# A change to a kernel

A Trainium2 kernel in raw Bass. Each change is traced through the code before it is run; then its result is given, and at the end why.

## The inputs

From the reference program:

~~~python
D_MODEL = 1024
BATCH = 1
SEQ = 256
DEPTH = 2
HEAD_DIM = 64
GDN_WIDTH = 3 * D_MODEL // 8
CONV_WIDTH = D_MODEL // 4
FOX_WIDTH = D_MODEL - GDN_WIDTH - CONV_WIDTH
MIX_WIDTH = GDN_WIDTH + CONV_WIDTH + FOX_WIDTH
GDN_HEADS = GDN_WIDTH // HEAD_DIM
FOX_HEADS = FOX_WIDTH // HEAD_DIM
GDN_SHORT_CONV = 4
GDN_CHUNK = 64
CONV_KERNEL = 31
FOX_BLOCK = 128
FFN_DENSE = ((8 * D_MODEL // 3 + 127) // 128) * 128
N_EXPERTS = 8
TOP_K = 2
FFN_EXPERT = 7 * D_MODEL // 2
MOE_BLOCK = 128
N_DENSE = (DEPTH + 1) // 2
N_MOE = DEPTH // 2
DEEPNORM_ALPHA = (2 * DEPTH) ** 0.25
DEEPNORM_BETA = (8 * DEPTH) ** -0.25
LN_EPS = 1e-5
NORM_EPS = 1e-6
IN_SIZES = (GDN_WIDTH, GDN_WIDTH, GDN_WIDTH, GDN_HEADS, GDN_HEADS, GDN_WIDTH,
            2 * CONV_WIDTH,
            FOX_WIDTH, FOX_WIDTH, FOX_WIDTH, FOX_HEADS)
IN_COLS = sum(IN_SIZES)
DEPTH_2 = 1
CHUNK = 64
Q_BLOCK = 128
A_HEADS = 8
A_HEAD_DIM = 64
A_WIDTH = A_HEADS * A_HEAD_DIM
IDX_HEADS = 4
IDX_DIM = 64
TOPK_MAX = 256
def setup_inputs(seed=0):
    out = dict(first_inputs(seed))
    for name, value in second_inputs(seed + 1).items():
        if name != "x":
            out[name + "_2"] = value
    return out
def setup_inputs(seed=0):
    import zlib
    import numpy as np
    out = dict(_drawn_inputs(seed))
    spreads = {}
    factors = {'gdn_norm_w': 3.026,
     'cnv_dw_b': 3.656,
     'cnv_ln_g': 3.473,
     'cnv_ln_b': 7.7,
     'ffn1_norm_2': 4.639,
     'mix_norm_2': 3.427,
     'a_q_gain_2': 8.0,
     'a_k_gain_2': 8.0,
     'ssm_lambda_re_2': 64.0,
     'ssm_lambda_im_2': 27.8,
     'ssm_log_dt_2': 30.232,
     'ssm_b_re_2': 39.816,
     'ssm_b_im_2': 40.448,
     'ssm_c_re_2': 40.36,
     'ssm_c_im_2': 39.4,
     'mem_norm_2': 8.0,
     'm_q_gain_2': 8.0,
     'm_k_gain_2': 8.0,
     'ffn2_norm_2': 7.118,
     'final_norm_2': 7.762,
     'rel_bias_2': 4.414}
    for name, (base, spread) in spreads.items():
        noise = np.random.default_rng([zlib.crc32(name.encode()), seed]).standard_normal(out[name].shape)
        drawn = base * np.exp(spread * noise) if base else spread * noise
        out[name] = jnp.asarray(drawn.astype(out[name].dtype))
    for name, factor in factors.items():
        out[name] = (out[name] * factor).astype(out[name].dtype)
    return out
~~~

## The kernel

This version passes the check below. Parts that the changes do not touch are left out, as marked.

~~~python
from contextlib import ExitStack
import numpy as np
import concourse.bass as bass
from concourse import mybir
F32 = mybir.dt.float32
F32R = mybir.dt.float32r
I32 = mybir.dt.int32
ALU = mybir.AluOpType
ACT = mybir.ActivationFunctionType
AX_X = mybir.AxisListType.X
P = 128
D = 1024
T = 256
TT = T // P
DT = D // P
DEPTH = 2
ALPHA = float((2 * DEPTH) ** 0.25)
LN_EPS, NORM_EPS = 1e-5, 1e-6
HD = 64
GW, CW, XW = 384, 256, 384
H = GW // HD
HP = H // 2
# ... lines 23 to 29 left out
C_QKV, C_DECAY, C_GATE = 0, 1152, 1164
C_GLUA, C_GLUB, C_FQ, C_FV, IN_COLS = 1548, 1804, 2060, 2828, 3218
PROJ = [(C_DECAY, 198, "tokA"), (C_FV, 195, "tokC"), (C_FV + 195, 195, "tokC")]
# ... lines 33 to 41 left out
LEVELS = 6
NEG = -1.0e30
HEADS1 = DEPTH * H
AH, IH, MH = 8, 4, 4
# ... lines 46 to 98 left out
    at, out = 0, {}
# ... lines 100 to 113 left out
        self.eng, self.sem, self.n = eng, sem, 0
    def do(self, ins):
        self.n += 1
        ins.then_inc(self.sem, 1)
    def settle(self):
        self.eng.wait_ge(self.sem, self.n)
class Ring:
    def __init__(self, data, loaded, used, hi_done, lo_done, shift=0):
        self.data, self.loaded, self.used, self.shift = data, loaded, used, shift
        self.hi_done, self.lo_done = hi_done, lo_done
        self.before = None
# ... lines 125 to 162 left out
def two_block_kernel(nc, a, out):
    CO, CONST_W = constant_offsets()
    with ExitStack() as ctx:
# ... lines 166 to 179 left out
        def sem(name):
            if name not in S:
                S[name] = ctx.enter_context(nc.semaphore(name))
            return S[name]
        bank = [ctx.enter_context(nc.psum_tensor(f"bank{i}", [P, 512], F32)) for i in range(8)]
        def bk(i, *dims):
            n = int(np.prod(dims))
            v = bank[i][:, 0:n]
            if len(dims) == 2:
                v = v.rearrange("p (a b) -> p a b", a=dims[0])
            if len(dims) == 3:
                v = v.rearrange("p (a b c) -> p a b c", a=dims[0], b=dims[1])
            return v
        consts = sb("consts_sb", [P, CONST_W])
        def const(name, k=0, w=None):
            o, width = CO[name]
            w = w or width
            return consts[:, o + k * w:o + (k + 1) * w]
        ident, ones, half = const("ident"), const("ones"), const("half")
# ... lines 199 to 207 left out
        cln = sb("cln", [P, DEPTH, 2, CW])
# ... lines 209 to 213 left out
        arena = sb("arena", [P, ARENA])
        class Area:
            def __init__(self, at=0):
                self.at = at
            def __call__(self, *dims):
                n = int(np.prod(dims))
                v = arena[:, self.at:self.at + n]
                self.at += n
                if self.at > ARENA:
                    raise ValueError(self.at)
                names = "abcd"[:len(dims)]
                if len(dims) > 1:
                    v = v.rearrange("p (" + " ".join(names) + ") -> p " + " ".join(names),
                                    **{k: d for k, d in zip(names[:-1], dims[:-1])})
                return v
# ... lines 229 to 240 left out
        ar = Area()
        mixed = ar(TT, D)
        tokA, tokC = ar(TT, 396), ar(TT, 390)
        at_qkv_raw = ar.at
        qkv_raw = ar(9, 3 + T)
        qkv = ar(9, T)
        fqk = ar(6, T)
        uraw = ar(2, TAPS - 1 + T)
        sigb = ar(2, T)
        uconv = sigb
        at_gm = ar.at
        GM, GU = ar(TT, H, P), ar(TT, H, P)
        X, Y = GM, GU
# ... lines 254 to 265 stand in the diff
        sq = Zs
        rn = Cl[0].rearrange("p a b c -> p (a b c)").rearrange("p (a b) -> p a b", a=6)
        def ffn_buffers(which, at, silu):
            ar = Area(at)
            return (silu, ar(2, TT, FC), split_parts(f"hT_hi{which}", "arena", ar.at, 2, 2, T),
                    split_parts(f"hT_lo{which}", "arena", ar.at + 4 * T, 2, 2, T))
        ar = Area()
# ... lines 273 to 287 left out
        ss12, rr12 = sm(TT * H), sm(TT * H)
        bst, mv, std, rstd = sm(TT, 2, 6), sm(TT, 2), sm(TT), sm(TT)
        fneg, fsum, frec = sm(H, TT), sm(H, TT), sm(H, TT)
# ... lines 291 to 296 left out
        ar = Area()
# ... lines 298 to 304 left out
        bias = ar(AH, 3 * P)
# ... lines 306 to 320 left out
        over = Area(at_q)
# ... lines 322 to 345 left out
        def bc(ap, axis, n):
            v = ap.unsqueeze(axis)
            shape = list(v.shape)
            shape[axis] = n
            return v.broadcast_to(shape)
# ... lines 351 to 361 left out
        def pick(h):
            return slice(HD * (h % 2), HD * (h % 2) + HD)
        proj_on_act = [m for m in range(len(PROJ)) if m != GLUA_LOAD]
        def act_proj(l, m):
            return l * len(proj_on_act) + proj_on_act.index(m) + 1
# ... lines 367 to 458 left out
        def _(pool):
# ... lines 460 to 467 left out
            def mixer(l):
                pool.wait_ge(sem("logs_ready"), l + 1)
                for j in range(TT):
                    nc.gpsimd.tensor_tensor(four(GM[:, j]), bc(bc(const("gt64"), 1, HP), 1, 2), bc4(gs[:, j, 0:H], P), ALU.mult).then_inc(sem("masked_logs"), 1)
                    nc.gpsimd.tensor_tensor(four(GU[:, j]), bc(bc(const("le64"), 1, HP), 1, 2), bc4(gs[:, j, 0:H], P), ALU.mult).then_inc(sem("masked_logs"), 1)
                for j in range(TT):
                    nc.gpsimd.tensor_tensor(GF[:, j], bc(const("gt256", j, T), 1, H), bc(gs[:, j, H:2 * H], 2, T), ALU.mult).then_inc(sem("masked_forget"), 1)
                for j in range(TT):
                    pool.wait_ge(sem("gdn_act"), 12 * l + 1 + 2 * (j + 1))
                    nc.gpsimd.tensor_tensor(four(Dm[:, j]), four(Dm[:, j]), bc4(beta[:, j], P), ALU.mult).then_inc(sem("decay_beta"), 1)
                for j in range(TT):
                    pool.wait_ge(sem("gdn_act"), 12 * l + 5 + 2 * (j + 1))
                    nc.gpsimd.tensor_tensor(DTm[:, j], DTm[:, j], bc(const("le64"), 1, H), ALU.mult).then_inc(sem("decay_causal"), 1)
                for n in range(LEVELS):
                    for j in range(TT):
                        if n == 0:
                            pool.wait_ge(sem("lower_ready"), l * 4 + 2 * (j + 1))
                        if n >= 2:
                            pool.wait_ge(sem("inv_z"), l * 24 + (n - 2) * 4 + 4)
                        if n == 2:
                            pool.wait_ge(sem("inv_upd"), l * 24 + 4)
                        nc.gpsimd.tensor_tensor(Cl[n % 2][:, j], Lm[:, j], bc(const("lvl", n, P), 1, H), ALU.mult).then_inc(sem("coupling"), 1)
# ... lines 490 to 496 left out
            def states_parameters():
                g, tt = nc.gpsimd, nc.gpsimd.tensor_tensor
                pool.wait_ge(sem("params2_loaded"), 16 * 16)
                g.tensor_copy(relb_bc[0:32], bc(relb[0:32, :], 2, P)).then_inc(sem("pool_stage"), 1)
# ... lines 501 to 557 left out
            nc.gpsimd.tensor_copy(prow2[R2_LDT:R2_LDT + NS, :].rearrange("j (q p) -> j q p", q=2), bc(log_dt[0:NS, :], 2, HD)).then_inc(sem("dt_spread"), 1)
# ... lines 559 to 590 left out
            for j, (o, w) in enumerate(((0, P), (P, T))):
                first = 255 - P * j
                src = bass.AP(tensor=toep.tensor, offset=first, ap=[[511, P], [P * 512, AH], [1, w]])
                pool.dma_start(bias[:, :, o:o + w], src).then_inc(sem("bias_loaded"), 16)
            pool.wait_ge(sem("bias_loaded"), 32)
            pool.wait_ge(sem("dve_stage"), stage("keys_chosen"))
            for h in range(AH):
                nc.gpsimd.tensor_tensor(bias[:, h, :], bias[:, h, :], score, ALU.add).then_inc(sem("bias_ready"), 1)
# ... lines 599 to 601 left out
        def _(pe):
# ... lines 603 to 616 left out
            def mixer(l):
# ... lines 618 to 622 left out
                for m, (c, w, kind) in enumerate(PROJ):
                    ring.arrived(pe, n0 + m)
                    if m >= 4:
                        if m - 4 == GLUA_LOAD:
                            pe.wait_ge(sem("glu_ready"), l + 1)
                        else:
                            pe.wait_ge(sem("proj_act"), act_proj(l, m - 4))
# ... lines 630 to 653 left out
                for m in range(8):
                    j, hb, tr = m % 4 // 2, m % 2, m // 4
                    if m >= 3:
                        pe.wait_ge(sem("gdn_act"), 12 * l + m - 2)
                    src = (GU if tr else GM)[:, j, 3 * hb:3 * hb + 3, :].rearrange("p a b -> p (a b)")
                    mm(bk(4 + (m + 1) % 4, 384), const("gt64") if tr else const("le64"), src, start=True, stop=True).then_inc(sem("gdn_psum"), 1)
                for m in range(3):
# ... lines 661 to 666 stand in the diff
                for m, (t0, j) in enumerate([(3, 0), (3, 1), (6, 0), (6, 1)]):
# ... lines 668 to 674 stand in the diff
                        pe.wait_ge(sem("kv_scaled"), 6 * l + (2, 4, 5, 6)[m % 4])
                    for t in range(3):
                        h = 2 * t + hb
                        i = mm(bk(m % 4 + (0 if tr else 4), 3, P)[:, t], qkv[pick(h), 3 + h // 2, P * j:P * j + P],
                               qkv[pick(h), (0 if tr else 3) + h // 2, P * j:P * j + P], start=True, stop=True)
                    i.then_inc(sem("kk_psum"), 1)
                for n in range(LEVELS):
                    for g in range(4):
                        j, hb = g // 2, g % 2
# ... lines 684 to 691 left out
                        i.then_inc(sem("inv_z"), 1)
                    if n == 0:
                        continue
                    for g in range(4):
                        j, hb = g // 2, g % 2
                        pe.wait_ge(sem("inv_zs"), 4 * (5 * l + n - 1) + g + 1)
# ... lines 698 to 702 left out
                        for t in range(3):
                            h = 3 * hb + t
                            i = mm(bk(5 + 2 * (g % 2), 3, P)[:, t], X[:, j, h], Zs[:, j, h], start=True, stop=True)
                        i.then_inc(sem("inv_xy"), 1)
                pe.wait_ge(sem("inv_upd"), 4 * 6 * (l + 1))
                pe.wait_ge(sem("kv_scaled"), 6 * (l + 1))
                for j in range(TT):
                    for h in range(H):
                        i = mm(bk(j, H, HD)[:, h], Y[:, j, slot(h)], vb[:, j, HD * h:HD * h + HD], start=True, stop=True)
                    i.then_inc(sem("uw_psum"), 1)
                    for h in range(H):
# ... lines 714 to 719 stand in the diff
                    if n:
                        pe.wait_ge(sem("o_ready"), 4 * l + n)
                    for h in range(H):
                        i = mm(bk(4 + h % 2, HP, HD)[r, h // 2], wT[pick(h), j, h // 2, r], S_st[pick(h), h // 2, :], start=True, stop=True)
                    i.then_inc(sem("ws_psum"), 1)
                    for h in range(H):
                        mm(bk(2 + h % 2, HP, HD)[r, h // 2], qkv[pick(h), h // 2, P * j + CHUNK * (n % 2):P * j + CHUNK * (n % 2) + CHUNK], S_st[pick(h), h // 2, :], start=True, stop=True)
                    pe.wait_ge(sem("vnew_ready"), 2 * (4 * l + n + 1))
                    for h in range(H):
                        i = mm(bk(6, HP, HD)[pick(h), h // 2], kend[r, j, HD * h:HD * h + HD], u_sb[r, j, HD * h:HD * h + HD], start=True, stop=True)
                    i.then_inc(sem("supd_psum"), 1)
# ... lines 731 to 778 stand in the diff
                    n = n0 + len(PROJ) + m
                    ring.arrived(pe, n)
                    wt = ring.slot(n).rearrange("p (k c) -> p k c", k=DT)
                    for j in range(TT):
                        for k in range(DT):
# ... lines 784 to 837 left out
            def moe():
# ... lines 839 to 848 left out
                mm(bank[5][:, 2 * E:3 * E], ones, sel[:, 1], start=False, stop=True).then_inc(sem("pe_stage"), 1)
# ... lines 850 to 886 left out
            def prepare():
                pe.wait_ge(sem("params2_loaded"), 16 * 16)
                pe.wait_ge(sem("dt_spread"), 1)
                nc.tensor.transpose(bank[4][:, 0:ROWS2], prow2[0:ROWS2, :], ident[0:ROWS2, 0:ROWS2]).then_inc(sem("pcol_psum"), 1)
            def prepare_more():
# ... lines 892 to 902 left out
                for h in range(AH):
                    if h >= 2:
                        pe.wait_ge(sem("toep_act"), h - 1)
                    mm(bank[5 + h % 2][:, :], relb_bc[0:32, h, :], const("hot")[0:32, :], start=True, stop=True).then_inc(sem("toep_psum"), 1)
# ... lines 907 to 913 left out
            def branches():
# ... lines 915 to 949 left out
                for h in range(IH):
                    q = [qiT[pick(h), h // 2, P * j:P * j + P] for j in range(TT)]
                    mm(bank[4 + h][:, 0:P], q[0], kiT[pick(h), 0:P], start=True, stop=True)
                    mm(bank[4 + h][:, P:3 * P], q[1], kiT[pick(h), :], start=True, stop=True).then_inc(sem("idx_psum"), 1)
# ... lines 954 to 985 left out
                def scores(h):
                    b = 4 + h % 2
                    if h >= AH + 2:
                        pe.wait_ge(sem("head_p"), 2 * (HEADS1 + h - 1))
                    elif h >= 2:
                        pe.wait_ge(sem("head_biased"), HEADS1 + h - 1)
                    if h < AH:
                        mm(bank[b][:, 0:P], qaT[pick(h), h // 2, 0:P], kaT[pick(h), 0:P], start=True, stop=True)
                        i = mm(bank[b][:, P:3 * P], qaT[pick(h), h // 2, P:T], kaT[pick(h), :], start=True, stop=True)
                    else:
                        g = h - AH
                        for j in range(TT):
                            i = mm(bk(b, 2, T)[:, j], qmT[pick(g), g // 2, P * j:P * j + P], mkT[pick(g), g // 2, :], start=True, stop=True)
                    i.then_inc(sem("head_scores"), 1)
                def turn_p(h):
                    pe.wait_ge(sem("head_p"), 2 * (HEADS1 + h + 1))
                    if h >= 2:
                        pe.wait_ge(sem("head_pT"), HEADS1 + h - 1)
                    for t in range(3 if h < AH else 4):
                        i = nc.tensor.transpose(bk(6 + h % 2, 4, P)[:, t], ap_[h % 2][:, P * t:P * t + P], ident)
                    i.then_inc(sem("head_pT_psum"), 1)
                def weigh(h):
                    pe.wait_ge(sem("head_pT"), HEADS1 + h + 1)
                    pt = apT[h % 2]
                    if h < AH:
                        vv = [kva[:, j, HD:] for j in range(TT)]
                        mm(bk(2, AH, HD)[:, h], pt[:, 0:P], vv[0], start=True, stop=True)
                        mm(bk(3, AH, HD)[:, h], pt[:, P:2 * P], vv[0], start=True, stop=False)
                        i = mm(bk(3, AH, HD)[:, h], pt[:, 2 * P:3 * P], vv[1], start=False, stop=True)
                    else:
                        g = h - AH
                        if g == 0:
                            pe.wait_ge(sem("y_read"), 2)
                        for j in range(TT):
                            for k in range(TT):
                                i = mm(bk(j, MH, HD)[:, g], pt[:, P * (2 * j + k):P * (2 * j + k + 1)], mkv[:, k, T + HD * g:T + HD * g + HD], start=k == 0, stop=k == 1)
                    i.then_inc(sem("head_o"), 1)
# ... lines 1023 to 1031 left out
                pe.wait_ge(sem("head_pT"), HEADS1 + AH + MH)
# ... lines 1033 to 1091 left out
        def _(act):
            def a_(o, i, f, inc, **kw):
                nc.scalar.activation(o, i, f, **kw).then_inc(sem(inc), 1)
# ... lines 1095 to 1110 left out
            def high(f, at, r=0):
                f.ring.arrived(act, f.n0 + at, r)
                nc.scalar.activation(f.hi_slot(f.n0 + at), f.ring.slot(f.n0 + at), ACT.Copy).then_inc(f.ring.hi_done, 1)
# ... lines 1114 to 1148 left out
            def mixer(l):
# ... lines 1150 to 1191 left out
                for m in range(3):
                    act.wait_ge(sem("short_silu"), 9 * l + 2 * m + 2)
                    a_(sq.rearrange("p a b c -> p (a b c)")[:, 512 * m:512 * m + 512].rearrange("p (a b) -> p a b", a=2),
                       qkv[:, 2 * m:2 * m + 2, :], ACT.Square, "qk_squares")
                act.wait_ge(sem("gdn_psum"), 12 * l + 1)
                a_(eg[:, :, :], bk(4, TT, 24), ACT.Exp, "gdn_act")
                for m in range(8):
                    j, hb, tr = m % 4 // 2, m % 2, m // 4
                    act.wait_ge(sem("gdn_psum"), 12 * l + m + 2)
                    a_((DTm if tr else Dm)[:, j, 3 * hb:3 * hb + 3, :], bk(4 + (m + 1) % 4, 3, P), ACT.Exp, "gdn_act")
# ... lines 1202 to 1224 stand in the diff
                        act.wait_ge(sem("head_pT_psum"), H * l + h - 1)
                    a_(fp[h % 2][:, 0:P], fs[h % 2][:, 0:P], ACT.Exp, "head_p", bias=fneg[:, h, 0:1], accum_out=fsum[:, h, 0:1])
                    a_(fp[h % 2][:, P:3 * P], fs[h % 2][:, P:3 * P], ACT.Exp, "head_p", bias=fneg[:, h, 1:2], accum_out=fsum[:, h, 1:2])
                weights(0)
                for h in range(H):
                    if h + 1 < H:
                        weights(h + 1)
                    act.wait_ge(sem("head_pT_psum"), H * l + h + 1)
# ... lines 1233 to 1238 stand in the diff
                    high((ffn, experts)[l], at)
                norm_std(2 * l)
                (split_xT, xT_out)[l](3 * l + 2)
            def moe():
                f = experts
                act.wait_ge(sem("router_max"), 1)
                for j in range(TT):
                    a_(ex[:, j], lgt[:, j], ACT.Exp, "router_exp", bias=m1[:, j:j + 1])
# ... lines 1247 to 1298 left out
            def branches():
# ... lines 1300 to 1347 left out
                def weights(h):
                    act.wait_ge(sem("head_max"), HEADS1 + h + 1)
                    if h >= 2:
                        act.wait_ge(sem("head_pT_psum"), HEADS1 + h - 1)
# ... lines 1352 to 1360 left out
                for h in range(AH + MH):
                    if h + 1 < AH + MH:
                        weights(h + 1)
                    act.wait_ge(sem("head_pT_psum"), HEADS1 + h + 1)
                    if h >= 2:
                        act.wait_ge(sem("head_o"), HEADS1 + h - 1)
# ... lines 1367 to 1387 left out
            for l in range(DEPTH):
# ... lines 1389 to 1396 left out
                act.dma_start(cln[:, l, 0, :], a["cnv_ln_g"][l].partition_broadcast(P)).then_inc(ld, 16)
                act.dma_start(cln[:, l, 1, :], a["cnv_ln_b"][l].partition_broadcast(P)).then_inc(ld, 16)
# ... lines 1399 to 1424 left out
        def _(dve):
            v = nc.vector
            st = Steps(dve, sem("dve_steps"))
            def xT_out(u, scale=None, actT=actT, banks=(0, 1, 2, 3)):
                for b in (1, 3):
# ... lines 1430 to 1432 left out
                    else:
                        st.do(v.tensor_scalar(actT[:, 2 * b, :], bk(banks[b], 2, T)[:, 0], scale(2 * b), None, ALU.mult))
                        v.tensor_scalar(actT[:, 2 * b + 1, :], bk(banks[b], 2, T)[:, 1], scale(2 * b + 1), None, ALU.mult).then_inc(sem("xT_dve"), 1)
# ... lines 1436 to 1445 left out
            def low(f, at, r=0):
                dve.wait_ge(f.ring.hi_done, f.m0 + at + 1 + r * 6)
                w = f.ring.slot(f.n0 + at)
                v.tensor_tensor(f.lo_slot(f.n0 + at), w, f.hi_slot(f.n0 + at), ALU.subtract).then_inc(f.ring.lo_done, 1)
# ... lines 1450 to 1514 left out
            def mixer(l):
# ... lines 1516 to 1532 left out
                dve.wait_ge(sem("proj_act"), act_proj(l, 2))
# ... lines 1534 to 1541 left out
                v.tensor_tensor(gs[:, :, :], s1[:, :, :], bc(hpar[:, l, 12:24], 1, TT), ALU.mult).then_inc(sem("logs_ready"), 1)
                for t in range(9):
                    ld = 3 + t // 2
                    dve.wait_ge(sem("proj_act"), act_proj(l, ld))
# ... lines 1546 to 1554 left out
                dve.wait_ge(sem("proj_act"), act_proj(l, GLUA_LOAD - 1))
                v.tensor_tensor(uraw[:, :, TAPS - 1:], bk(GLUA_LOAD % 4, 2, T), sigb[:, :, :], ALU.mult).then_inc(sem("glu_ready"), 1)
                dve.wait_ge(sem("glu_ready"), l + 1)
                for k in range(TAPS):
                    if k:
                        st.settle()
                    for t in range(2):
                        if k == 0:
                            i = v.tensor_scalar(uconv[:, t, :], uraw[:, t, 0:T], taps(l, 0, t), pcol[:, l, R_DWB + t:R_DWB + t + 1], ALU.mult, ALU.add)
                        else:
                            i = v.scalar_tensor_tensor(uconv[:, t, :], uraw[:, t, k:k + T], taps(l, k, t), uconv[:, t, :], ALU.mult, ALU.add)
# ... lines 1566 to 1577 stand in the diff
                st.settle()
                for p in range(2):
                    for q in range(2):
                        st.do(v.tensor_copy(eglp[HD * q:HD * q + HD, :, p, :], eg[HD * q:HD * q + HD, :, 12 + 6 * p + q:18 + 6 * p:2]))
                for j in range(TT):
                    dve.wait_ge(sem("kv_tok"), 4 * l + j + 1)
                    kt = bk(j, H, HD)
                    v.tensor_tensor(kbe[:, j].rearrange("p (h d) -> p h d", h=H), kt, bc(cb[:, j], 2, HD), ALU.mult).then_inc(sem("kv_scaled"), 1)
                    v.tensor_tensor(kend[:, j].rearrange("p (h d) -> p h d", h=H), kt, bc(eg[:, j, 6:12], 2, HD), ALU.mult).then_inc(sem("kv_scaled"), 1)
                for j in range(TT):
                    dve.wait_ge(sem("kv_tok"), 4 * l + 2 + j + 1)
                    v.tensor_tensor(vb[:, j].rearrange("p (h d) -> p h d", h=H), bk(2 + j, H, HD), bc(beta[:, j], 2, HD), ALU.mult).then_inc(sem("kv_scaled"), 1)
                for m in range(4):
                    j, hb = m // 2, m % 2
                    dve.wait_ge(sem("kk_psum"), 8 * l + m + 1)
                    dve.wait_ge(sem("decay_beta"), 2 * l + j + 1)
                    v.tensor_tensor(Lm[:, j, 3 * hb:3 * hb + 3, :], bk(4 + m, 3, P), Dm[:, j, 3 * hb:3 * hb + 3, :], ALU.mult).then_inc(sem("lower_ready"), 1)
                for m in range(4):
                    j, hb = m // 2, m % 2
                    dve.wait_ge(sem("kk_psum"), 8 * l + 4 + m + 1)
                    dve.wait_ge(sem("decay_causal"), 2 * l + j + 1)
                    v.tensor_tensor(AT[:, j, 3 * hb:3 * hb + 3, :], bk(m, 3, P), DTm[:, j, 3 * hb:3 * hb + 3, :], ALU.mult).then_inc(sem("intra_ready"), 1)
                for n in range(LEVELS):
                    for g in range(4):
                        j, hb = g // 2, g % 2
                        hs = slice(3 * hb, 3 * hb + 3)
                        if n == 0:
                            dve.wait_ge(sem("inv_z"), 24 * l + g + 1)
                            st.do(v.tensor_tensor(X[:, j, hs, :], bc(ident, 1, 3), Cl[0][:, j, hs, :], ALU.subtract))
                            v.tensor_tensor(Y[:, j, hs, :], bc(ident, 1, 3), bk(g, 3, P), ALU.subtract).then_inc(sem("inv_upd"), 1)
# ... lines 1608 to 1611 left out
                        v.tensor_tensor(Y[:, j, hs, :], Y[:, j, hs, :], bk(5 + 2 * (g % 2), 3, P), ALU.subtract).then_inc(sem("inv_upd"), 1)
                v.tensor_copy(S_st[:, :, :], S_st[:, :, :]).then_inc(sem("state_ready"), 1)
                dve.wait_ge(sem("uw_act"), 4 * (l + 1))
                for n in range(4):
# ... lines 1616 to 1619 left out
                    for q in range(2):
                        uq = u_sb[r, j, :].rearrange("p (t q d) -> p q t d", q=2, d=HD)[:, q]
                        v.tensor_tensor(uq, uq, bk(4 + q, HP, HD)[r], ALU.subtract).then_inc(sem("vnew_ready"), 1)
                    dve.wait_ge(sem("supd_psum"), 4 * l + n + 1)
                    st.do(v.tensor_tensor(S_st[:, :, :], S_st[:, :, :], bc(eglp[:, j, p, :], 2, HD), ALU.mult))
                    for q in range(2):
# ... lines 1626 to 1631 stand in the diff
                dve.wait_ge(sem("gate_silu"), l + 1)
                for j in range(TT):
# ... lines 1634 to 1639 stand in the diff
                dve.wait_ge(sem("o_std"), l + 1)
                st.do(v.reciprocal(rr12[:, :], rr12[:, :]))
                st.settle()
                for j in range(TT):
                    m3 = mixed[:, j, 0:GW].rearrange("p (h d) -> p h d", h=H)
# ... lines 1645 to 1681 stand in the diff
                xT_out(3 * l + 1, lambda t: pcol[:, l, R_MIX + t:R_MIX + t + 1])
                for at in range(2):
                    low((ffn, experts)[l], at)
                for m in range(OUT_LOADS):
                    dve.wait_ge(ring.used, n0 + len(PROJ) + m + 1)
                    xs = x[:, :, FC * m:FC * m + FC]
# ... lines 1688 to 1694 left out
            def moe():
# ... lines 1696 to 1699 left out
                v.tensor_reduce(m1[:, :], lgt[:, :, :], AX_X, ALU.max, negate=True).then_inc(sem("router_max"), 1)
# ... lines 1701 to 1737 left out
                def choose(it):
# ... lines 1739 to 1741 left out
                    v.tensor_scalar(Pm[:, 1, :], const("iota"), poscol[:, 1:2], None, ALU.is_equal).then_inc(sem("perm_ready"), 1)
                def weigh(it):
                    v.tensor_copy(gcol[:, :], gate.rearrange("p j a e -> p j (a e)")[:, :, bass.ds(it, 1)].rearrange("p j o -> p (j o)")).then_inc(sem("gcol_ready"), 1)
                    dve.wait_ge(sem("gcol_ready"), it + 1)
                    v.tensor_scalar(PG[:, 0, :], Pm[:, 0, :], gcol[:, 0:1], None, ALU.mult)
                    v.tensor_scalar(PG[:, 1, :], Pm[:, 1, :], gcol[:, 1:2], None, ALU.mult).then_inc(sem("pg_ready"), 1)
# ... lines 1748 to 1824 left out
            def lambda_inverse():
# ... lines 1826 to 1829 left out
                v.reciprocal(q26[15][:, :], lam2[:, 0, :]).then_inc(sem("dve_stage"), 1)
# ... lines 1831 to 1836 left out
            def keys_norm():
# ... lines 1838 to 1841 left out
                v.tensor_reduce(ssq[:, 0:TT * MH].rearrange("p (j h) -> p j h", j=TT), mk_sq.rearrange("p j (h d) -> p j h d", d=HD), AX_X, ALU.add).then_inc(sem("dve_stage"), 1)
# ... lines 1843 to 1851 left out
            def branches():
# ... lines 1853 to 1858 left out
                v.tensor_reduce(ssq.rearrange("p (j h) -> p j h", j=TT), hbuf[:, :, 0:832].rearrange("p j (h d) -> p j h d", d=HD), AX_X, ALU.add).then_inc(sem("dve_stage"), 1)
# ... lines 1860 to 1922 left out
                for h in range(AH + MH):
                    dve.wait_ge(sem("head_scores"), HEADS1 + h + 1)
                    if h >= 2:
                        dve.wait_ge(sem("head_p"), 2 * (HEADS1 + h - 1))
                    if h < AH:
                        dve.wait_ge(sem("bias_ready"), h + 1)
                        v.tensor_tensor(al[h % 2], bk(4 + h % 2, 3 * P), bias[:, h, :], ALU.add).then_inc(sem("head_biased"), 1)
                        dve.wait_ge(sem("head_biased"), HEADS1 + h + 1)
                        st.do(v.tensor_reduce(aneg[:, h, 0:1], al[h % 2][:, 0:P], AX_X, ALU.max, negate=True))
                        v.tensor_reduce(aneg[:, h, 1:2], al[h % 2][:, P:3 * P], AX_X, ALU.max, negate=True).then_inc(sem("head_max"), 1)
                    else:
                        v.tensor_reduce(aneg[:, h, :], bk(4 + h % 2, TT, T), AX_X, ALU.max, negate=True).then_inc(sem("head_max"), 1)
                    if h == AH + 1:
                        op(v.reciprocal(arec[:, 0:AH], asum[:, 0:AH]))
                        dve.wait_ge(sem("head_o"), HEADS1 + AH)
# ... lines 1938 to 1942 left out
                dve.wait_ge(sem("head_p"), 2 * (HEADS1 + AH + MH))
                op(v.reciprocal(arec[:, AH:], asum[:, AH:]))
                dve.wait_ge(sem("head_o"), HEADS1 + AH + MH)
# ... lines 1946 to 2031 left out
~~~

## The check

Each version is built for the chip and then run in the instruction-level simulator with its race detector on. The run must end, and the outputs must be finite and agree with the reference within bounds. A version can fail by a data race, a semaphore race, a deadlock, NaN or inf, wrong values, a read of memory that it has not written, or a refusal by the build. The simulator fills memory that was never written with NaN and refuses most reads of bytes that still belong to an earlier tile. The race detector takes semaphore waits and drains, with what follows from them, as order. Queue order serves between TensorE's matmuls and transposes, except in the row-tile case below; on another engine it does not order a compute instruction's write after an earlier compute instruction's read, whatever the distance. It also counts as data races, when nothing orders them, two engines on one PSUM bank and 32-partition quadrant, reads included; two matmuls from different row tiles of one tiling mode into one bank and quadrant; and two Pool instructions in which different Q7 cores both read or both write the same 16 partitions, the cores being counted from each operand's start partition. A wait on an engine's compute instruction covers its earlier compute instructions. Most reads of SBUF or PSUM bytes last written under another tensor's name are refused, padding included.

## Change 1, to the kernel above

~~~diff
--- before.py
+++ after.py
@@ -254,12 +254,13 @@
         Dm, DTm = ar(TT, H, P), ar(TT, H, P)
         Lm, AT = Dm, DTm
         Cl = [ar(TT, H, P) for _ in range(2)]
+        at_cl = ar.at - TT * H * P
         Zs = ar(TT, H, P)
         kend, vb = ar(TT, GW), ar(TT, GW)
         GF = ar(TT, H, T)
         over = Area(at_qkv_raw)
         kbe, u_sb, wT = over(TT, GW), over(TT, GW), over(TT, HP, P)
-        over = Area(at_gm)
+        over = Area(at_cl)
         fs, fp, fpT = ([over(3 * P) for _ in range(2)] for _ in range(3))
         S_st = ar(HP, HD)
         oq = ar(GW)
@@ -661,6 +662,43 @@
                     pe.wait_ge(sem("gdn_act"), 12 * l + 6 + m)
                     pe.wait_ge(sem("qk_squares"), 3 * l + m + 1)
                     mm(bk(4 + (m + 9) % 4, 512), half, sq.rearrange("p a b c -> p (a b c)")[:, 512 * m:512 * m + 512], start=True, stop=True).then_inc(sem("gdn_psum"), 1)
+                pe.wait_ge(sem("masked_forget"), 2 * (l + 1))
+                pe.wait_ge(sem("gdn_act"), 12 * (l + 1))
+                pe.wait_ge(sem("proj_act"), act_proj(l, len(PROJ) - 1))
+                def scores(h):
+                    b = 4 + h % 2
+                    if h >= 2:
+                        pe.wait_ge(sem("head_biased"), H * l + h - 1)
+                    q = [fqk[pick(h), h // 2, P * j:P * j + P] for j in range(TT)]
+                    k = fqk[pick(h), 3 + h // 2, :]
+                    mm(bank[b][:, 0:P], q[0], k[:, 0:P], start=True, stop=False)
+                    mm(bank[b][:, 0:P], const("le"), GF[:, 0, h, 0:P], start=False, stop=True)
+                    mm(bank[b][:, P:3 * P], q[1], k, start=True, stop=False)
+                    mm(bank[b][:, P:3 * P], ones, GF[:, 0, h, :], start=False, stop=False)
+                    mm(bank[b][:, P:3 * P], const("le"), GF[:, 1, h, :], start=False, stop=True).then_inc(sem("head_scores"), 1)
+                def turn_p(h):
+                    pe.wait_ge(sem("head_p"), 2 * (H * l + h + 1))
+                    if h >= 2:
+                        pe.wait_ge(sem("head_pT"), H * l + h - 1)
+                    for t in range(3):
+                        i = nc.tensor.transpose(bk(6 + h % 2, 3, P)[:, t], fp[h % 2][:, P * t:P * t + P], ident)
+                    i.then_inc(sem("head_pT_psum"), 1)
+                def weigh(h):
+                    pe.wait_ge(sem("head_pT"), H * l + h + 1)
+                    v = [tokC[:, j, HD * h:HD * h + HD] for j in range(TT)]
+                    pt = fpT[h % 2]
+                    mm(bk(2, H, HD)[:, h], pt[:, 0:P], v[0], start=True, stop=True)
+                    mm(bk(3, H, HD)[:, h], pt[:, P:2 * P], v[0], start=True, stop=False)
+                    mm(bk(3, H, HD)[:, h], pt[:, 2 * P:3 * P], v[1], start=False, stop=True).then_inc(sem("head_o"), 1)
+                scores(0)
+                for h in range(H):
+                    if h + 1 < H:
+                        scores(h + 1)
+                    turn_p(h)
+                    if h:
+                        weigh(h - 1)
+                weigh(H - 1)
+                pe.wait_ge(sem("fox_done"), l + 1)
                 pe.wait_ge(sem("qk_normed"), l + 1)
                 pe.wait_ge(sem("glu_ready"), l + 1)
                 pe.wait_ge(sem("proj_act"), act_proj(l, len(PROJ) - 1))
@@ -668,7 +706,6 @@
                     for t in range(3):
                         i = nc.tensor.transpose(bk(m, 3, P)[:, t], qkv[:, t0 + t, P * j:P * j + P], ident)
                     i.then_inc(sem("kv_tok"), 1)
-                pe.wait_ge(sem("gdn_act"), 12 * (l + 1))
                 for m in range(8):
                     j, hb, tr = m % 4 // 2, m % 2, m // 4
                     if tr:
@@ -714,6 +751,11 @@
                         i = mm(bk(2 + j, HP, P)[pick(h), h // 2], kbe[:, j, HD * h:HD * h + HD], Y[:, j, slot(h)], start=True, stop=True)
                     i.then_inc(sem("uw_psum"), 1)
                 pe.wait_ge(sem("uw_act"), 4 * (l + 1))
+                pe.wait_ge(sem("conv_done"), l + 1)
+                for j in range(TT):
+                    for t in range(2):
+                        i = nc.tensor.transpose(bk(j, 2, P)[:, t], uconv[:, t, P * j:P * j + P], ident)
+                    i.then_inc(sem("conv_tok"), 1)
                 for n in range(4):
                     j, r = n // 2, slice(CHUNK * (n % 2), CHUNK * (n % 2) + CHUNK)
                     pe.wait_ge(sem("state_ready"), 5 * l + n + 1)
@@ -731,48 +773,7 @@
                     for h in range(H):
                         i = mm(bk(7, H, HD)[r, h], AT[r, j, slot(h), r], u_sb[r, j, HD * h:HD * h + HD], start=True, stop=True)
                     i.then_inc(sem("o_psum"), 1)
-                pe.wait_ge(sem("conv_done"), l + 1)
-                for j in range(TT):
-                    for t in range(2):
-                        i = nc.tensor.transpose(bk(j, 2, P)[:, t], uconv[:, t, P * j:P * j + P], ident)
-                    i.then_inc(sem("conv_tok"), 1)
-                pe.wait_ge(sem("masked_forget"), 2 * (l + 1))
-                pe.wait_ge(sem("o_ready"), 4 * (l + 1))
-                def scores(h):
-                    b = 4 + h % 2
-                    if h >= 2:
-                        pe.wait_ge(sem("head_biased"), H * l + h - 1)
-                    q = [fqk[pick(h), h // 2, P * j:P * j + P] for j in range(TT)]
-                    k = fqk[pick(h), 3 + h // 2, :]
-                    mm(bank[b][:, 0:P], q[0], k[:, 0:P], start=True, stop=False)
-                    mm(bank[b][:, 0:P], const("le"), GF[:, 0, h, 0:P], start=False, stop=True)
-                    mm(bank[b][:, P:3 * P], q[1], k, start=True, stop=False)
-                    mm(bank[b][:, P:3 * P], ones, GF[:, 0, h, :], start=False, stop=False)
-                    mm(bank[b][:, P:3 * P], const("le"), GF[:, 1, h, :], start=False, stop=True).then_inc(sem("head_scores"), 1)
-                def turn_p(h):
-                    pe.wait_ge(sem("head_p"), 2 * (H * l + h + 1))
-                    if h >= 2:
-                        pe.wait_ge(sem("head_pT"), H * l + h - 1)
-                    for t in range(3):
-                        i = nc.tensor.transpose(bk(6 + h % 2, 3, P)[:, t], fp[h % 2][:, P * t:P * t + P], ident)
-                    i.then_inc(sem("head_pT_psum"), 1)
-                def weigh(h):
-                    pe.wait_ge(sem("head_pT"), H * l + h + 1)
-                    if h == 0:
-                        pe.wait_ge(sem("conv_ln"), 2 * (l + 1))
-                    v = [tokC[:, j, HD * h:HD * h + HD] for j in range(TT)]
-                    pt = fpT[h % 2]
-                    mm(bk(2, H, HD)[:, h], pt[:, 0:P], v[0], start=True, stop=True)
-                    mm(bk(3, H, HD)[:, h], pt[:, P:2 * P], v[0], start=True, stop=False)
-                    mm(bk(3, H, HD)[:, h], pt[:, 2 * P:3 * P], v[1], start=False, stop=True).then_inc(sem("head_o"), 1)
-                scores(0)
-                for h in range(H):
-                    if h + 1 < H:
-                        scores(h + 1)
-                    turn_p(h)
-                    if h:
-                        weigh(h - 1)
-                weigh(H - 1)
+                pe.wait_ge(sem("conv_out"), l + 1)
                 transpose_x(3 * l + 1, mixed, (sem("mixed_ready"), l + 1))
                 actT_arrived(3 * l + 1)
                 for m in range(OUT_LOADS):
@@ -1202,23 +1203,6 @@
                 for m in range(3):
                     act.wait_ge(sem("gdn_psum"), 12 * l + m + 10)
                     a_(rn[:, 2 * m:2 * m + 2, :], bk(4 + (m + 9) % 4, 2, T), ACT.Sqrt, "gdn_act", bias=NORM_EPS)
-                a_(tokA[:, :, 12:396], tokA[:, :, 12:396], ACT.Silu, "gate_silu")
-                for n in range(1, LEVELS):
-                    for g in range(4):
-                        j, hb = g // 2, g % 2
-                        act.wait_ge(sem("inv_z"), 24 * l + 4 * n + g + 1)
-                        a_(Zs[:, j, 3 * hb:3 * hb + 3, :], bk(g, 3, P), ACT.Copy, "inv_zs")
-                for j in range(TT):
-                    act.wait_ge(sem("uw_psum"), 4 * l + 2 * j + 1)
-                    a_(u_sb[:, j, :], bk(j, GW), ACT.Copy, "uw_act")
-                    act.wait_ge(sem("uw_psum"), 4 * l + 2 * j + 2)
-                    a_(wT[:, j], bk(2 + j, HP, P), ACT.Copy, "uw_act")
-                act.wait_ge(sem("o_sumsq"), l + 1)
-                a_(rr12[:, :], ss12[:, :], ACT.Sqrt, "o_std", scale=1.0 / HD, bias=NORM_EPS)
-                act.wait_ge(sem("conv_var"), l + 1)
-                a_(std[:, 0:TT], mv[:, :, 1], ACT.Sqrt, "conv_std", bias=LN_EPS)
-                act.wait_ge(sem("conv_normed"), l + 1)
-                a_(mixed[:, :, GW:GW + CW], mixed[:, :, GW:GW + CW], ACT.Silu, "conv_out")
                 def weights(h):
                     act.wait_ge(sem("head_max"), H * l + h + 1)
                     if h >= 2:
@@ -1233,6 +1217,23 @@
                     if h >= 2:
                         act.wait_ge(sem("head_o"), H * l + h - 1)
                     a_(fpT[h % 2], bk(6 + h % 2, 384), ACT.Copy, "head_pT")
+                a_(tokA[:, :, 12:396], tokA[:, :, 12:396], ACT.Silu, "gate_silu")
+                for n in range(1, LEVELS):
+                    for g in range(4):
+                        j, hb = g // 2, g % 2
+                        act.wait_ge(sem("inv_z"), 24 * l + 4 * n + g + 1)
+                        a_(Zs[:, j, 3 * hb:3 * hb + 3, :], bk(g, 3, P), ACT.Copy, "inv_zs")
+                for j in range(TT):
+                    act.wait_ge(sem("uw_psum"), 4 * l + 2 * j + 1)
+                    a_(u_sb[:, j, :], bk(j, GW), ACT.Copy, "uw_act")
+                    act.wait_ge(sem("uw_psum"), 4 * l + 2 * j + 2)
+                    a_(wT[:, j], bk(2 + j, HP, P), ACT.Copy, "uw_act")
+                act.wait_ge(sem("conv_var"), l + 1)
+                a_(std[:, 0:TT], mv[:, :, 1], ACT.Sqrt, "conv_std", bias=LN_EPS)
+                act.wait_ge(sem("o_sumsq"), l + 1)
+                a_(rr12[:, :], ss12[:, :], ACT.Sqrt, "o_std", scale=1.0 / HD, bias=NORM_EPS)
+                act.wait_ge(sem("conv_normed"), l + 1)
+                a_(mixed[:, :, GW:GW + CW], mixed[:, :, GW:GW + CW], ACT.Silu, "conv_out")
                 xT_out(3 * l + 1, lambda t: pcol[:, l, R_MIX + t:R_MIX + t + 1])
                 act.wait_ge(sem("mixed_ready"), l + 1)
                 for at in range(2):
@@ -1566,12 +1567,31 @@
                         if (k, t) != (TAPS - 1, 1):
                             st.do(i)
                 i.then_inc(sem("conv_done"), 1)
-                for m in range(3):
-                    dve.wait_ge(sem("gdn_act"), 12 * l + 10 + m)
-                    st.do(v.reciprocal(rn[:, 2 * m:2 * m + 2, :], rn[:, 2 * m:2 * m + 2, :]))
-                st.settle()
-                st.do(v.scalar_tensor_tensor(qkv[:, 0:3, :], qkv[:, 0:3, :], HD ** -0.5, rn[:, 0:3, :], ALU.mult, ALU.mult))
-                v.tensor_tensor(qkv[:, 3:6, :], qkv[:, 3:6, :], rn[:, 3:6, :], ALU.mult).then_inc(sem("qk_normed"), 1)
+                for h in range(H):
+                    dve.wait_ge(sem("head_scores"), H * l + h + 1)
+                    if h >= 2:
+                        dve.wait_ge(sem("head_p"), 2 * (H * l + h - 1))
+                    v.tensor_tensor(fs[h % 2], bk(4 + h % 2, 384), const("foxmask"), ALU.add).then_inc(sem("head_biased"), 1)
+                    dve.wait_ge(sem("head_biased"), H * l + h + 1)
+                    st.do(v.tensor_reduce(fneg[:, h, 0:1], fs[h % 2][:, 0:P], AX_X, ALU.max, negate=True))
+                    v.tensor_reduce(fneg[:, h, 1:2], fs[h % 2][:, P:3 * P], AX_X, ALU.max, negate=True).then_inc(sem("head_max"), 1)
+                    if h < 3:
+                        dve.wait_ge(sem("gdn_act"), 12 * l + 10 + h)
+                        st.do(v.reciprocal(rn[:, 2 * h:2 * h + 2, :], rn[:, 2 * h:2 * h + 2, :]))
+                    elif h == 3:
+                        st.settle()
+                        st.do(v.scalar_tensor_tensor(qkv[:, 0:3, :], qkv[:, 0:3, :], HD ** -0.5, rn[:, 0:3, :], ALU.mult, ALU.mult))
+                    elif h == 4:
+                        v.tensor_tensor(qkv[:, 3:6, :], qkv[:, 3:6, :], rn[:, 3:6, :], ALU.mult).then_inc(sem("qk_normed"), 1)
+                dve.wait_ge(sem("head_p"), 2 * H * (l + 1))
+                st.do(v.reciprocal(frec[:, :, :], fsum[:, :, :]))
+                st.settle()
+                dve.wait_ge(sem("head_o"), H * (l + 1))
+                for j in range(TT):
+                    i = v.tensor_tensor(mixed[:, j, GW + CW:].rearrange("p (h d) -> p h d", h=H), bk(2 + j, H, HD), bc(frec[:, :, j], 2, HD), ALU.mult)
+                    if j == 0:
+                        st.do(i)
+                i.then_inc(sem("fox_done"), 1)
                 dve.wait_ge(sem("qk_normed"), l + 1)
                 dve.wait_ge(sem("act_gate"), 3 * l + 3)
                 st.do(v.tensor_tensor(cb[:, :, :], beta[:, :, :], eg[:, :, 0:6], ALU.mult))
@@ -1626,6 +1646,13 @@
                         st.do(v.tensor_tensor(oq[r].rearrange("p (t q d) -> p q t d", q=2, d=HD)[:, q], bk(2 + q, HP, HD)[r], bc(eg[r, j, q:6:2], 2, HD), ALU.mult))
                     st.settle()
                     v.tensor_tensor(S_st[:, :, :], S_st[:, :, :], bk(6, HP, HD), ALU.add).then_inc(sem("state_ready"), 1)
+                    if n == 1:
+                        dve.wait_ge(sem("conv_tok"), 2 * (l + 1))
+                        for j in range(TT):
+                            st.do(v.bn_stats(bst[:, j, 0, :], bk(j, CW)))
+                        st.settle()
+                        st.do(v.bn_aggr(mv[:, 0, :], bst[:, 0, 0, :]))
+                        v.bn_aggr(mv[:, 1, :], bst[:, 1, 0, :]).then_inc(sem("conv_var"), 1)
                     dve.wait_ge(sem("o_psum"), 4 * l + n + 1)
                     v.tensor_tensor(mixed[r, j, 0:GW], oq[r], bk(7, GW)[r], ALU.add).then_inc(sem("o_ready"), 1)
                 dve.wait_ge(sem("o_ready"), 4 * (l + 1))
@@ -1634,6 +1661,15 @@
                     st.do(v.tensor_tensor(kbe[:, j, :], mixed[:, j, 0:GW], mixed[:, j, 0:GW], ALU.mult))
                 st.settle()
                 v.tensor_reduce(ss12[:, :], kbe.rearrange("p j (h d) -> p (j h) d", h=H), AX_X, ALU.add).then_inc(sem("o_sumsq"), 1)
+                dve.wait_ge(sem("conv_std"), l + 1)
+                st.do(v.reciprocal(rstd[:, 0:TT], std[:, 0:TT]))
+                st.settle()
+                for j in range(TT):
+                    v.tensor_scalar(mixed[:, j, GW:GW + CW], bk(j, CW), mv[:, j, 0:1], rstd[:, j:j + 1], ALU.subtract, ALU.mult).then_inc(sem("conv_ln"), 1)
+                dve.wait_ge(sem("conv_ln"), 2 * (l + 1))
+                st.do(v.tensor_tensor(mixed[:, :, GW:GW + CW], mixed[:, :, GW:GW + CW], bc(cln[:, l, 0, :], 1, TT), ALU.mult))
+                st.settle()
+                v.tensor_tensor(mixed[:, :, GW:GW + CW], mixed[:, :, GW:GW + CW], bc(cln[:, l, 1, :], 1, TT), ALU.add).then_inc(sem("conv_normed"), 1)
                 for j in range(TT):
                     m3 = mixed[:, j, 0:GW].rearrange("p (h d) -> p h d", h=H)
                     st.do(v.tensor_tensor(m3, m3, bc(nrmw[:, l, :], 1, H), ALU.mult))
@@ -1645,37 +1681,7 @@
                     st.do(v.tensor_tensor(m3, m3, bc(rr12[:, H * j:H * j + H], 2, HD), ALU.mult))
                 st.settle()
                 for j in range(TT):
-                    st.do(v.tensor_tensor(mixed[:, j, 0:GW], mixed[:, j, 0:GW], tokA[:, j, 12:396], ALU.mult))
-                dve.wait_ge(sem("conv_tok"), 2 * (l + 1))
-                for j in range(TT):
-                    st.do(v.bn_stats(bst[:, j, 0, :], bk(j, CW)))
-                st.settle()
-                st.do(v.bn_aggr(mv[:, 0, :], bst[:, 0, 0, :]))
-                v.bn_aggr(mv[:, 1, :], bst[:, 1, 0, :]).then_inc(sem("conv_var"), 1)
-                dve.wait_ge(sem("conv_std"), l + 1)
-                st.do(v.reciprocal(rstd[:, 0:TT], std[:, 0:TT]))
-                st.settle()
-                for j in range(TT):
-                    v.tensor_scalar(mixed[:, j, GW:GW + CW], bk(j, CW), mv[:, j, 0:1], rstd[:, j:j + 1], ALU.subtract, ALU.mult).then_inc(sem("conv_ln"), 1)
-                dve.wait_ge(sem("conv_ln"), 2 * (l + 1))
-                st.do(v.tensor_tensor(mixed[:, :, GW:GW + CW], mixed[:, :, GW:GW + CW], bc(cln[:, l, 0, :], 1, TT), ALU.mult))
-                st.settle()
-                v.tensor_tensor(mixed[:, :, GW:GW + CW], mixed[:, :, GW:GW + CW], bc(cln[:, l, 1, :], 1, TT), ALU.add).then_inc(sem("conv_normed"), 1)
-                for h in range(H):
-                    dve.wait_ge(sem("head_scores"), H * l + h + 1)
-                    if h >= 2:
-                        dve.wait_ge(sem("head_p"), 2 * (H * l + h - 1))
-                    v.tensor_tensor(fs[h % 2], bk(4 + h % 2, 384), const("foxmask"), ALU.add).then_inc(sem("head_biased"), 1)
-                    dve.wait_ge(sem("head_biased"), H * l + h + 1)
-                    st.do(v.tensor_reduce(fneg[:, h, 0:1], fs[h % 2][:, 0:P], AX_X, ALU.max, negate=True))
-                    v.tensor_reduce(fneg[:, h, 1:2], fs[h % 2][:, P:3 * P], AX_X, ALU.max, negate=True).then_inc(sem("head_max"), 1)
-                dve.wait_ge(sem("head_p"), 2 * H * (l + 1))
-                st.do(v.reciprocal(frec[:, :, :], fsum[:, :, :]))
-                st.settle()
-                dve.wait_ge(sem("head_o"), H * (l + 1))
-                dve.wait_ge(sem("conv_out"), l + 1)
-                for j in range(TT):
-                    i = v.tensor_tensor(mixed[:, j, GW + CW:].rearrange("p (h d) -> p h d", h=H), bk(2 + j, H, HD), bc(frec[:, :, j], 2, HD), ALU.mult)
+                    i = v.tensor_tensor(mixed[:, j, 0:GW], mixed[:, j, 0:GW], tokA[:, j, 12:396], ALU.mult)
                     if j == 0:
                         st.do(i)
                 i.then_inc(sem("mixed_ready"), 1)
~~~

### Trace

1. Hunks in order.
   - Areas: adds `at_cl`; `fs`, `fp`, `fpT` move from `at_gm` to `at_cl`.
   - PE: the forget attention (`scores`, `turn_p`, `weigh`, banks 2 to 7) moves ahead of the `kv_tok` transposes. `fox_done` is new, and the `gdn_act` wait moves up.
   - PE: the `conv_tok` transposes (banks 0, 1) move ahead of the four-chunk loop. The old attention block goes, with its `o_ready` and `conv_ln` waits, and a `conv_out` wait is added.
   - ACT: attention weights come before `gate_silu`, `inv_zs` and `uw_act`; `conv_std` comes before `o_std`.
   - DVE: attention with the `rn` work interleaved, then `fox_done`; `bn_stats` at n = 1; conv normalisation after `o_sumsq`; `mixed_ready` now on the gated product.

2. Sizes. `TT*H*P` = 2*6*128 = 1536 words. After the `Cl` list, `ar.at` is the end of `Cl[1]`, so `at_cl` is the start of `Cl[1]`. Six buffers of 384 words take 2304. `fs` fills words 0 to 767 of `Cl[1]`, `fp` fills 768 to 1535, and `fpT` fills the first 768 words of `Zs`, which has 1536. `S_st` and `oq` still come from `ar`, so the total does not grow.

3. `fpT` over `sq`, since `sq = Zs`. Can ACT overwrite squares that PE still reads? Before its first `head_pT` copy ACT has passed `act.wait_ge(sem("gdn_psum"), 12 * l + m + 10)` for m = 2, value 12l+12, which is the last matmul reading `sq`. Later the `inv_zs` copies overwrite `fpT`; they wait on `inv_z` from PE instructions issued after `weigh(5)`. Both directions are ordered.

4. `fs` and `fp` over `Cl[1]`. Pool writes `Cl[1]` first at n = 1, after its n = 0, j = 1 wait on `lower_ready` 4l+4. DVE increments `lower_ready` after `dve.wait_ge(sem("head_p"), 2 * H * (l + 1))` and the full `head_o` wait, so ACT's reads of `fs` and PE's reads of `fp` are over; DVE's own reductions precede `head_max`. In layer 1 the old `Cl[1]` readers lie behind `inv_z`, the whole feed-forward and the next projections.

5. `rn` is `Cl[0]`, which the new buffers do not touch. At h = 0, 1, 2 DVE waits `gdn_act` 12l+10, 11, 12, the three Sqrt results. At h = 3 `st.settle()` completes all three reciprocals before the q product; at h = 4 the k product increments `qk_normed`. ACT's Square reads of `qkv` precede the Sqrt results. Pool's overwrite of `Cl[0]` waits on `lower_ready`, later on DVE.

6. Inputs of the early scores. `fqk` and `tokC` are projections; every projection but the GLU one counts in `proj_act`, and PE waits its last value. The evacuation lines themselves are left out. `GF` is closed by `masked_forget` 2(l+1), which Pool posts before it waits on any `gdn_act`, so that wait cannot stall PE in a ring.

7. Banks entering the attention. Banks 4 to 7 held the `gdn_psum` results; `gdn_act` 12(l+1) is 1 + 8 + 3 = 12 reads per layer, all done. Banks 2 and 3 held projections, and DVE reads one GLU bank. Could `weigh(0)` write that bank before the GLU read, as the `glu_ready` wait now stands after the attention? `weigh(0)` waits `head_pT`, which follows `head_p`, which waits `head_max` from DVE, which follows the GLU product and the convolution on DVE. The chain covers it even if the GLU bank is 2 or 3.

8. Handshake by hand, l = 0.
   - PE issues scores 0 and 1; DVE posts `head_max` 1, and ACT posts `head_p` 2.
   - DVE h = 1 gives `head_max` 2, and ACT's `weights(1)` runs before the first `fpT` copy. PE's scores(1) needs nothing from that copy, and `turn_p(0)` needs `head_p` 2.
   - h = 2: scores(2) needs `head_biased` 1; DVE needs `head_p` 2 before reusing `fs[0]`; ACT needs `head_pT_psum` 1 before reusing `fp[0]`.
   - h = 5: `turn_p(5)` needs `head_p` 12 and `head_pT` 4; `weigh(5)` needs `head_pT` 6; DVE then sees `head_o` 6 and posts `fox_done` 1.
   
   The inserted `gdn_act` waits were already met before scores(0). No cycle forms, and each count is raised by one engine.

9. Leaving the attention. PE waits `fox_done` before `kv_tok` writes banks 0 to 3, so DVE's reads of 2 and 3 are over. The `kk_psum` matmuls in 4 to 7 follow DVE's score reads by the same wait, and ACT's reads of 6 and 7 by `head_pT` 6. `frec` is read after a `settle`. The attention part of `mixed` lies at words 640 to 1023 of each token half; nothing printed in this mixer uses those bytes otherwise, and `mixed_ready` later on DVE covers both writes.

10. Early convolution transposes. Banks 0 and 1 were last read by ACT into `u_sb`; `uw_act` 4(l+1) closes that. `conv_done` comes from DVE before the attention. The chunk loop writes banks 4/5, 2/3, 6 and 7, so 0 and 1 hold until DVE's n = 1 `bn_stats` and the later `tensor_scalar`. Each operand is 256 fp32 words in one bank, legal for VectorE per the Trainium skill's PSUM page.

11. Statistics order. DVE settles after `bn_stats`; `conv_var` covers both aggregates. ACT, having finished `uw_act`, posts `conv_std`, then waits `o_sumsq`. DVE posts `o_sumsq` before waiting `conv_std`, so the two do not block each other. `rstd` is settled before use, and `mv` is ordered through `conv_std`. The two `conv_ln` writes are waited before scaling, and scaling is settled before the add.

12. Does dropping DVE's `conv_out` wait expose the transpose of `mixed`? PE now has `pe.wait_ge(sem("conv_out"), l + 1)` ahead of `transpose_x`, which is handed `mixed_ready`. ACT's Silu waits `conv_normed`, after DVE's last read of banks 0 and 1. For the removed `o_ready` wait, `conv_out` also follows DVE's chunk-loop reads, so banks 2 to 7 are free as well. The internals of `transpose_x` are left out.

13. End of the mixer. The gated j = 0 product goes through `st.do`, the j = 1 product posts `mixed_ready`, and a wait on it covers both. `gate_silu` is waited earlier on DVE, and ACT issues it once the attention ends, before `inv_zs`. ACT still waits `mixed_ready` before the `high` splits, so the feed-forward buffers start no earlier relative to this data.

14. Weighing. Arithmetic is unchanged and only the order moves. The riskiest new access is `fs`, `fp`, `fpT` over `Cl[1]` and `Zs`, closed by the `gdn_psum` wait on entry and by the `head_p` and `head_o` waits ahead of `lower_ready` on exit. The remaining risk lies in evacuation and helper lines left out. A pass is the forecast.

Verdict before the run: it passes the check (chance of passing: 88 in 100).

### Result

The version read memory that it had not written, or went out of bounds.

~~~text
RuntimeError: Attempt to read data for sbuf tensor arena (id: 20) accessed memory that's partially uninitialized
~~~

## Trying a fix

The message reports a read of `arena` bytes that nothing had written; it names neither instruction nor layer. In the DVE chunk loop, n = 1 sets `j, r = n // 2, ...`, so j = 0 and r = 64:128. The block that the change inserted then runs `for j in range(TT):` around `bn_stats` and leaves j = 1. The following `mixed[r, j, 0:GW]` therefore stores chunk 1 in token half 1, and n = 3 later overwrites it. In layer 0, `mixed[64:128, 0, 0:GW]` stays unwritten until the squares into `kbe` read it. A repair must have the store below the block use the chunk's j. Renaming the inner index does that and leaves the early statistics in place. The other moved loops printed in the diff rebind no index that is needed afterwards.

~~~diff
--- before.py
+++ after.py
@@ -1649,6 +1649,6 @@
                     if n == 1:
                         dve.wait_ge(sem("conv_tok"), 2 * (l + 1))
-                        for j in range(TT):
-                            st.do(v.bn_stats(bst[:, j, 0, :], bk(j, CW)))
+                        for tok in range(TT):
+                            st.do(v.bn_stats(bst[:, tok, 0, :], bk(tok, CW)))
                         st.settle()
                         st.do(v.bn_aggr(mv[:, 0, :], bst[:, 0, 0, :]))
~~~

With `tok` as the inner index, j is still 0 when n = 1 stores its output, so the four chunks write all of `mixed[:, :, 0:GW]` before the squares read it. No instruction, count or area size changes. The remaining risk is a second fault that the early stop hid, such as a race in the reordered attention or in left-out helper lines; the printed waits close the reused areas and banks, so a pass is likely. Chance of passing: 90 in 100.

The patched version passed the check.

The run bears out the cause: with `tok` as the inner index the check passes, though the patched version was not run on a chip. The patch cures the fault, adds no order and gives up nothing of the change. The sentence "No instruction, count or area size changes" is too wide: no instruction is added or removed, but the store at n = 1 gets its right destination back. One point was a guess: DVE's own `j, r = n // 2, ...` stands in left-out lines; the printed form is PE's. Setting j again after the statistics would also serve.

## Why change 1 failed

The deciding rule is Python scoping, read from the code: a `for` statement rebinds its name in the enclosing function while the program is generated. Refusing the read is the checker's rule. A chip would be harmed too: tokens 64 to 127 lose their GDN output and stale bytes enter the norm (not run). Before the change the `bn_stats` loop stood after the chunk loop, where j was free to be reused.

The trace in hindsight. Step 11 is where the fault was missed, though its sentences on order hold. It treats "DVE settles after `bn_stats`; `conv_var` covers both aggregates" as a matter of order only and leaves unchecked whether j still meant n // 2 at the write below the insertion. The diff prints the loop and, two context lines after the block, the use of j; tabulating (n, r, j) gives (0, low, 0), (1, high, 1), (2, low, 1), (3, high, 1), with (high, 0) missing.

Step 14's "Arithmetic is unchanged and only the order moves" is therefore false: the destination of one write changed. Its sentence "The remaining risk lies in evacuation and helper lines left out" is false too, since the loop and the use of j that it spoils are both printed in the diff. No step asked who writes each quarter of `mixed[:, :, 0:GW]` before the squares read it. The patched version keeps the areas of steps 2 to 4 and the handshake of step 8 as they were, and passes.

To carry over. When a block of Python moves within a function, compare the names that it binds, its loop variables included, with the names that the code below reads before setting them again. Where it lands in an unrolled loop, list the addresses written on the trip that runs the block.
